# A change to a kernel

A Trainium2 kernel in raw Bass. Each change is traced through the code before it is run; then its result is given, and at the end why.

## The inputs

From the reference program:

~~~python
D_MODEL = 2048
BATCH = 1
SEQ = 512
DEPTH = 1
D_MIX = D_MODEL
NSA_HEADS = 8
NSA_KV_HEADS = 2
NSA_GROUP = NSA_HEADS // NSA_KV_HEADS
NSA_HEAD_DIM = 128
NSA_WIDTH = NSA_HEADS * NSA_HEAD_DIM
NSA_KV_WIDTH = NSA_KV_HEADS * NSA_HEAD_DIM
CMP_BLOCK = 32
CMP_STRIDE = 16
SLC_BLOCK = 64
SLC_TOP_N = 16
WINDOW = 512
SLC_QBLK = 64
WIN_QBLK = 128
RWKV_WIDTH = D_MIX - NSA_WIDTH
RWKV_HEAD_DIM = 64
RWKV_HEADS = RWKV_WIDTH // RWKV_HEAD_DIM
DECAY_LORA = 64
AAA_LORA = 64
SHIFT_COLS = 3 * RWKV_WIDTH + DECAY_LORA + AAA_LORA
NUM_BUCKETS = 32
MAX_DISTANCE = 1024
NORM_EPS = 1e-6
RWKV_GN_EPS = 64e-5
COL_Q = NSA_WIDTH
COL_KV = 6 * NSA_KV_WIDTH
COL_GATE = 3 * NSA_HEADS
COL_ZA = NSA_WIDTH
COL_ZB = RWKV_WIDTH
IN_COLS = COL_Q + COL_KV + COL_GATE + COL_ZA + SHIFT_COLS + COL_ZB
DEPTH_2 = 2
CHUNK = 64
Q_BLOCK = 128
N_MIXERS = 2
EPS = 1e-6
A_HEADS = 16
A_NOPE = 128
A_ROPE = 64
A_QK = A_NOPE + A_ROPE
A_V = 128
A_Q_LORA = 512
A_KV_LORA = 512
A_WIDTH = A_HEADS * A_V
def setup_inputs(seed=0):
    out = dict(first_inputs(seed))
    for name, value in second_inputs(seed + 1).items():
        if name != "x":
            out[name + "_2"] = value
    return out
def setup_inputs(seed=0):
    import zlib
    import numpy as np
    out = dict(_drawn_inputs(seed))
    spreads = {}
    factors = {'cmp_pos_k': 8.0,
     'rwkv_ln_b': 3.672,
     'a_norm_2': 8.0,
     'a_q_norm_2': 8.0,
     'a_kv_norm_2': 8.0,
     'a_q_gain_2': 8.0,
     'a_k_gain_2': 8.0,
     'b_norm_2': 4.89,
     'b_q_gain_2': 8.0,
     'b_k_gain_2': 8.0,
     'b_lambda_q2_2': 36.07,
     'b_lambda_k2_2': 9.693,
     'b_subln_2': 178.058,
     'b_lambda_q1_2': 2.824,
     'b_lambda_k1_2': 5.071}
    for name, (base, spread) in spreads.items():
        noise = np.random.default_rng([zlib.crc32(name.encode()), seed]).standard_normal(out[name].shape)
        drawn = base * np.exp(spread * noise) if base else spread * noise
        out[name] = __import__('jax').numpy.asarray(drawn.astype(out[name].dtype))
    for name, factor in factors.items():
        out[name] = (out[name] * factor).astype(out[name].dtype)
    return out
~~~

## The kernel

This version passes the check below. Parts that the changes do not touch are left out, as marked.

~~~python
from contextlib import ExitStack, contextmanager
import numpy as np
import concourse.bass as bass
from concourse import mybir
F32 = mybir.dt.float32
F32R = mybir.dt.float32r
I32 = mybir.dt.int32
ALU = mybir.AluOpType
ACT = mybir.ActivationFunctionType
AX = mybir.AxisListType.X
P = 128
T = 512
# ... lines 13 to 21 left out
RW = 1024
NPAIR = RW // P
# ... lines 24 to 118 left out
class Kernel:
    def __init__(self, nc, ctx, dram):
# ... lines 121 to 125 left out
        self.XH = self.sb("XH", [P, KT, T], F32R)
        at.append(aligned(nc))
        self.XL = self.sb("XL", [P, KT, T], F32R)
# ... lines 129 to 132 left out
        self.C = self.sb("C", [P, nconst])
# ... lines 134 to 138 left out
        self.PSB = [ctx.enter_context(nc.psum_tensor(f"PS{i}", [P, T], F32)) for i in range(8)]
        self.PROJ = nc.dram_tensor("proj_scratch", [NPROJ, P, T], F32).ap()
        self.RESD = nc.dram_tensor("residual_scratch", [KT, P, T], F32).ap()
        self.MIXD = [nc.dram_tensor(f"mixed_scratch_{x}", [KT, P, T], F32).ap() for x in ("hi", "lo")]
# ... lines 143 to 159 left out
    def sb(self, name, shape, dt=F32):
        return self.ctx.enter_context(self.nc.sbuf_tensor(name, shape, dt))
    def sem(self, name):
        if self.scoped is None:
            return self.ctx.enter_context(self.nc.semaphore(name))
        self.scoped.append(self.nc.alloc_semaphore(name=name))
        return self.scoped[-1]
# ... lines 167 to 176 left out
    def prm(self, name, i=0):
        return self.PRM[:, bass.ds(i + PC[name], 1)]
# ... lines 179 to 187 left out
def f32(ap):
    return ap.bitcast(F32)
# ... lines 190 to 213 left out
def start(k, st, res_out):
    nc, d, B, C = k.nc, k.d, k.PSB, k.c
# ... lines 216 to 241 left out
    def low(engine, c, done):
        engine.tensor_tensor(k.XL[:, c, :], TM[c % 4], f32(k.XH[:, c, :]), ALU.subtract).then_inc(done, 1)
    with nc.Block() as block:
# ... lines 245 to 271 left out
        def _(pe):
# ... lines 273 to 279 left out
                        last = nc.tensor.transpose(TURN[g][:, c * P:(c + 1) * P], X[:, b, (4 * g + c) * P:(4 * g + c + 1) * P], C("ident"))
                    last.then_inc(turned, 1)
            pe.wait_ge(g_in, 16)
            nc.tensor.transpose(ROWB[:, 0:NG1], rows[0:NG1, 0, :], C("ident")[0:NG1, 0:NG1]).then_inc(g_t, 1)
# ... lines 284 to 295 left out
                last = nc.tensor.transpose(TURN[0][:, b * P:(b + 1) * P], rows[:, b, :], C("ident"))
# ... lines 297 to 299 left out
        def _(act):
# ... lines 301 to 306 left out
            def to_high(c):
                act.wait_ge(scaled, c + 1)
                A(k.XH[:, c, :], TM[c % 4], ACT.Copy).then_inc(high, 1)
# ... lines 310 to 328 left out
        def _(dve):
            V = nc.vector
            def factor(b):
# ... lines 332 to 334 left out
                V.tensor_scalar(DG[:, b, :], C("ident"), R4[:, b:b + 1], None, ALU.mult).then_inc(diag, 1)
            def scale(c):
# ... lines 337 to 341 left out
                V.scalar_tensor_tensor(out=TM[c % 4], in0=k.RES[:, c, :], scalar=k.prm("pre_g", c), in1=RSB[:, :], op0=ALU.mult, op1=ALU.mult).then_inc(scaled, 1)
# ... lines 343 to 376 left out
        self.by = {}
# ... lines 378 to 413 left out
    def matmuls(self, pe, n, bank, xh, xl, k0, start, stop, part=None):
# ... lines 415 to 507 left out
def nsa(k, st, tiles, ntile, res_out):
    nc, d = k.nc, k.d
    B, C = k.PSB, k.c
    room = Room(k, 8 * T)
    E = room.tiles(NH)
# ... lines 513 to 521 left out
    Z, EV, S = room.tiles(2), room.tiles(2), room.tiles(3)
# ... lines 523 to 540 left out
    h_mm, c_c, s_s, hb, o_mm, o_c = (k.sem("cmp_" + x) for x in ("hidden", "const", "sigmoid", "silu", "out", "copied"))
# ... lines 542 to 544 left out
    s_out, s_xh, s_xl, o_spill = (k.sem("nsa_" + x) for x in ("out", "hi", "lo", "spilled"))
    evac_d, a_sig, pair_in = k.sem("nsa_evacuated"), k.sem("nsa_sigmoid"), k.sem("nsa_pair_in")
# ... lines 547 to 565 left out
    with nc.Block() as block:
        @block.sync
        def _(sp):
# ... lines 569 to 584 left out
            def store(t):
                sp.wait_ge(evac_d, t + 1)
                j = features.index(t) % 2
                sp.dma_start(k.PROJ[tiles[t][1], :, :], EV[:, j, :]).then_inc(ev_out[j], 16)
            def spill(h):
                sp.wait_ge(s_xl, h + 1)
                for x in range(2):
                    sp.dma_start(k.MIXD[x][h, :, :], HL[:, x, :]).then_inc(o_spill, 16)
# ... lines 593 to 633 left out
            sp.wait_ge(o_spill, 32 * NH)
# ... lines 635 to 643 left out
        def _(pe):
            mm = nc.tensor.matmul
            def unit(u):
                t = u // 2
                if u % 2 == 0 and t >= 2:
                    pe.wait_ge(evac_d, t - 1)
# ... lines 650 to 661 left out
            def hidden(n):
                pe.wait_ge(w1_in, 32 * n + 32)
                pe.wait_ge(pos_c, n + 1)
                pe.wait_ge(evac_d, 2 * n + 2)
                if n:
                    pe.wait_ge(hb, 1)
# ... lines 668 to 670 left out
            def compressed(n):
                pe.wait_ge(hb, n + 1)
# ... lines 673 to 681 left out
            def turned_values(n):
                pe.wait_ge(evac_d, (where[VS0], where[VS0 + 1], where[VW0], where[VW0 + 1], where[G0])[n] + 1)
# ... lines 684 to 690 left out
                    last = nc.tensor.transpose(B[2 + n % 2][:, tb * P:tb * P + rows], src[0:rows, tb * P:(tb + 1) * P], C("ident")[0:rows, 0:rows])
                last.then_inc(v_t, 1)
            def scores(n):
# ... lines 694 to 700 left out
                if n % NI == 0:
                    pe.wait_ge(evac_d, where[Q0 + h] + 1)
# ... lines 703 to 711 left out
                    last = nc.tensor.transpose(B[2 + n % 2][0:w, kb * P:(kb + 1) * P], S[:, n % 3, kb * P:kb * P + w], C("ident"))
# ... lines 713 to 751 left out
        def _(act):
            A = nc.scalar.activation
            def silu(n):
                act.wait_ge(c_c, n + 1)
                if n:
                    act.wait_ge(hb, 1)
                A(SIGM, B[4][:, 0:NG], ACT.Sigmoid, bias=CST).then_inc(s_s, 1)
            def sigmoid(t):
# ... lines 760 to 762 left out
                if kind == "gates":
                    A(TM[0:NGATE, :], bank[0:NGATE, :], ACT.Sigmoid).then_inc(a_sig, 1)
# ... lines 765 to 768 left out
                A(Z[:, h % 2, :], bank[:, :], ACT.Sigmoid).then_inc(a_sig, 1)
# ... lines 770 to 783 left out
            def high(h):
                act.wait_ge(s_out, h + 1)
                if h:
                    act.wait_ge(o_spill, 32 * h)
# ... lines 788 to 817 left out
        def _(dve):
            V = nc.vector
            TTn, STT, TS = V.tensor_tensor, V.scalar_tensor_tensor, V.tensor_scalar
            def evac(t):
# ... lines 822 to 847 left out
                else:
                    dve.wait_ge(a_sig, sigmoids.index(t) + 1)
                    if kind == "gates":
                        V.tensor_copy(TM[0:NGATE, :], TM[0:NGATE, :]).then_inc(evac_d, 1)
                    else:
                        z = Z[:, (c - ZA0) % 2, :]
                        TTn(z, bank, z, ALU.mult).then_inc(evac_d, 1)
                    return
                V.tensor_copy(out, bank).then_inc(evac_d, 1)
# ... lines 857 to 863 left out
            def hidden(n):
# ... lines 865 to 872 left out
                STT(out=HB, in0=B[4][:, 0:NG], scalar=CST, in1=SIGM, op0=ALU.add, op1=ALU.mult).then_inc(hb, 1)
# ... lines 874 to 887 left out
            def bias(n):
# ... lines 889 to 898 left out
                STT(out=S[:, j, 0:w], in0=B[n % 2][:, 0:w], scalar=SCALE, in1=bb, op0=ALU.mult, op1=ALU.add).then_inc(s_b, 1)
# ... lines 900 to 914 left out
            def output(h):
                dve.wait_ge(s_pv, 3 * h + 3)
                dve.wait_ge(evac_d, where[ZA0 + h] + 1)
# ... lines 918 to 954 left out
class Marks:
    def __init__(self, k, tag, **order):
        self.order = {e: {n: j + 1 for j, n in enumerate(names)} for e, names in order.items()}
        self.sem = {e: k.sem(f"{tag}_{e}") for e in order}
        self.n = {e: len(names) for e, names in order.items()}
        self.next = dict.fromkeys(order, 0)
    def wait(self, eng, i, *steps):
        for s in steps if i >= 0 else ():
            e, name = s.split(".")
            eng.wait_ge(self.sem[e], i * self.n[e] + self.order[e][name])
    def did(self, instruction, e, name):
        assert self.order[e][name] == self.next[e] % self.n[e] + 1, (e, name, self.next[e] % self.n[e])
        self.next[e] += 1
        instruction.then_inc(self.sem[e], 1)
def rwkv(k, st, tiles, first, OU):
# ... lines 970 to 978 left out
    AR = k.STG
# ... lines 980 to 990 left out
    SQ = take(T)
    VB = SQ
# ... lines 993 to 998 left out
    OMK = take(NPAIR)
    QT, Y = take(T), take(T)
    EV = room.tiles(2)
    NL = len(LEVELS)
    C, B = k.c, k.PSB
# ... lines 1004 to 1007 left out
    N = Marks(k, "rwkvp",
              pe=["zw", "za", "ss", "rk", "tV", "tB", "tK", "tA", "bs"],
              act=["sgw", "sqk", "sga", "root", "rb", "ew", "ewi", "ewp", "am", "tokV", "tokB", "tokK", "tokA"],
              dve=["z0", "dr", "mr", "dk", "mk", "dv", "mv", "nmax", "nrec", "scan", "lp", "kn", "ba", "bt", "kp", "kt", "at", "rt", "bo", "wc", "bon"])
    G = Marks(k, "rwkvg", pe=["g0", "g1", "g2", "g3", "lm"], dve=["gb0", "gb1", "gb2", "gb3", "t0a", "tt0a", "t0b"])
    S = Marks(k, "rwkvs",
              pool=[f"lot{l}" for l in levels],
              pe=[f"{x}{h}{l}" for l in levels[:-1] for x in "xt" for h in halves] + ["uv"] + [f"{x}{h}{NL - 1}" for x in "xt" for h in halves] + ["pt0", "pt1", "gt0", "h0", "gt1", "h1", "q", "y"] + [f"s{c}" for c in range(1, NCH - 1)] + ["yf"],
              act=[f"xc{h}{l}" for l in levels for h in halves] + ["uvc", "ptc0", "ptc1"],
              dve=[f"ta{h}{l}" for l in levels for h in halves] + ["gti", "hb", "qt"] + [f"su{c}" for c in range(1, NCH - 1)])
    E = Marks(k, "rwkvy", pe=["cen", "var", "vt"], act=["yy", "sqy", "yc", "vsqrt", "vb", "xh"], dve=["ve", "vrec", "yn", "yb", "yz", "xl"])
# ... lines 1019 to 1025 stand in the diff
    PRE = 4
    NU = 2 * len(tiles)
    W0 = NU
    OUTB = out_banks(k)
# ... lines 1030 to 1035 stand in the diff
        return first + PRE + sum(NT[:i]) + j if j < NT[i] else None
    def stored(eng, t):
        m = t - first
        eng.wait_ge(s_store[m % 2], 16 * (m // 2) + 16)
    def blk(b):
        return slice(b * P, (b + 1) * P)
# ... lines 1042 to 1049 left out
    with nc.Block() as block:
        @block.sync
        def _(sp):
            def load(i):
# ... lines 1054 to 1057 left out
                for n, c0 in enumerate((R0, K0, V0)):
                    sp.dma_start(IN[:, n, 1:T + 1], k.PROJ[c0 + i, :, :]).then_inc(ld, 16)
                for e, w in ((0, "rwkv_w2"), (1, "rwkv_a2")):
                    sp.dma_start(W2[rows(e), :], d[w][0, :, i * P:(i + 1) * P]).then_inc(ld, 16)
            def gate(i):
                E.wait(sp, i - 1, "dve.xl")
                if 1 <= i <= NPAIR - KEPT:
# ... lines 1065 to 1070 stand in the diff
                sp.dma_start(k.PROJ[tiles[t][1], :, :], EV[:, m, :]).then_inc(s_store[m], 16)
            def spill(i):
                E.wait(sp, i, "dve.xl")
                for x, buf in enumerate((SQ, Z)):
                    sp.dma_start(k.MIXD[x][NPAIR + i, :, :], buf).then_inc(o_spill, 16)
# ... lines 1076 to 1080 left out
            for i in range(NPAIR):
                if i + 1 < NPAIR:
                    load(i + 1)
                for j in range(4):
# ... lines 1085 to 1088 left out
                    if j == 1 and 2 <= i < NPAIR - KEPT + 2:
                        spill(i - 2)
                    if j == 2 and tile(i, 0) is not None:
                        store(tile(i, 0))
                    if j == 3 and i:
                        gate(i - 1)
# ... lines 1095 to 1108 stand in the diff
        @block.gpsimd
        def _(pool):
            for i in range(NPAIR):
                for l in levels:
                    if l == 1:
                        G.wait(pool, i, "dve.gb3")
                        S.wait(pool, i - 1, f"pe.x1{NL - 1}")
                    elif l > 2:
# ... lines 1117 to 1119 left out
        def _(pe):
# ... lines 1121 to 1132 left out
            def piece(i, j):
                u = unit(i, j // 2)
                if u is None:
                    return
                t = u // 2
                if u % 2 == 0 and j % 2 == 0 and t > first:
                    pe.wait_ge(evac_d, t - first)
# ... lines 1140 to 1151 stand in the diff
                if j % 2 == 0 and j:
                    pe.wait_ge(evac_d, j // 2)
                st.matmuls(pe, u, B[FBK], k.XHT, k.XLT, 8 * (u % 2), u % 2 == 0, u % 2 == 1)
            def decays(i, e):
                if e == 0:
# ... lines 1157 to 1160 left out
                    N.wait(pe, i - 1, "act.tokA")
# ... lines 1162 to 1164 left out
            def key_sums(i):
# ... lines 1166 to 1168 left out
                for b in range(TB):
                    last = mm(B[6 if i else 5][:, 2 * b:2 * b + 2], SQN[:, blk(b)], C("cmask"), start=True, stop=True)
                N.did(last, "pe", "ss")
            def key_roots(i):
                N.wait(pe, i, "act.rb")
                S.wait(pe, i - 1, "act.uvc")
                for b in range(TB):
                    last = nc.tensor.transpose(B[7][:, blk(b)], RB[:, blk(b)], C("ident"))
# ... lines 1177 to 1182 left out
            def bs_turned(i):
                E.wait(pe, i - 2, "dve.yn")
# ... lines 1185 to 1192 left out
            def gram(i, g):
                if g < 2:
                    S.wait(pe, i - 1, ("dve.gti", "dve.hb")[g])
# ... lines 1196 to 1202 left out
            def lower(i):
                S.wait(pe, i - 1, "dve.qt")
                G.did(each(range(NCH), lambda c, e: mm(B[0][rows(e), tok(c)], AR[rows(e), 0, tok(c)], SQN[rows(e), tok(c)], start=True, stop=True)), "pe", "lm")
            def products(i, l):
                for h in halves:
                    S.wait(pe, i, f"pool.lot{l}")
                    if l == 1:
                        G.wait(pe, i, "dve.t0b")
                        S.wait(pe, i - 1, "dve.qt", f"dve.su{NCH - 2}")
# ... lines 1212 to 1228 left out
            def solved(i):
                S.wait(pe, i, "act.uvc")
                N.wait(pe, i, "act.tokA")
                for h in halves:
                    S.wait(pe, i, f"dve.ta{h}{NL - 1}")
                    S.did(each(range(HC), lambda c, e: mm(B[h][rows(e), blk(c)], TT[rows(e), h, 1, c, :], TOK[rows(e), 0:2, HC * h + c, :], start=True, stop=True)), "pe", f"pt{h}")
# ... lines 1235 to 1254 left out
            def state(i, c):
                S.wait(pe, i, "dve.hb" if c == 1 else f"dve.su{c - 1}")
                prev = HB[:, 0, :] if c == 1 else ST[:, c, :]
                S.did(each((c,), lambda c, e: mm(B[1][rows(e), 0:CH], GTI[rows(e), c, :], prev[rows(e), :], start=True, stop=True)), "pe", f"s{c}")
            def from_state(i):
                S.wait(pe, i, "dve.qt", f"dve.su{NCH - 2}")
# ... lines 1261 to 1263 left out
                S.did(each(range(1, NCH), one), "pe", "yf")
            def centred(i):
                E.wait(pe, i, "act.yy")
                if i + 1 < NPAIR:
# ... lines 1268 to 1273 stand in the diff
                for b in range(TB):
                    last = mm(B[5][:, 2 * b:2 * b + 2], SQ[:, blk(b)], C("cmask"), start=True, stop=True)
                E.did(last, "pe", "var")
            def out_roots(i):
# ... lines 1278 to 1286 stand in the diff
            ahead(2)
            decays(0, 1)
            key_sums(0)
            ahead(3)
            key_roots(0)
# ... lines 1292 to 1299 left out
                gram(0, g)
            lower(0)
            ahead(6)
            ahead(7)
            for i in range(NPAIR):
# ... lines 1305 to 1316 stand in the diff
                    if l == 1 and tail:
                        centred(i - 1)
                    if l in (2, 3) and more:
                        decays(i + 1, l - 2)
                    if l == 3 and tail:
# ... lines 1322 to 1344 left out
                    ks_turned(i + 1)
                    as_turned(i + 1)
                from_state(i)
                if more:
                    bonus_sums(i + 1)
# ... lines 1350 to 1362 stand in the diff
        def _(act):
            A = nc.scalar.activation
            act.wait_ge(w_m, 2)
            A(TW[0:64, :], TW[0:64, :], ACT.Tanh).then_inc(w_t, 1)
            def gates(i, e):
                if e == 0:
# ... lines 1369 to 1371 left out
                    N.did(A(LW, B[6][:, :], ACT.Sigmoid, bias=k.prm("w0", i)), "act", "sgw")
                else:
                    N.wait(act, i, "pe.za")
                    N.did(A(AS, B[6][:, :], ACT.Sigmoid, bias=k.prm("a0", i)), "act", "sga")
# ... lines 1376 to 1378 left out
            def sigmoid(t):
# ... lines 1380 to 1385 left out
                A(EV[:, m % 2, :], B[FBK][:, :], ACT.Sigmoid).then_inc(a_sig, 1)
            def squares(i):
# ... lines 1388 to 1390 left out
                N.did(A(SQN, M[:, 1, :], ACT.Square, scale=k.prm("k_k", i)), "act", "sqk")
# ... lines 1392 to 1399 left out
            def exps(i):
# ... lines 1401 to 1405 left out
                N.did(A(L, AS, ACT.Identity, scale=k.prm("k_a", i), bias=OMK[:, i:i + 1]), "act", "am")
# ... lines 1407 to 1410 left out
            def out_copy(i):
                S.wait(act, i, "pe.yf")
                E.wait(act, i - 1, "act.xh", "dve.xl")
                E.did(A(Y, B[5][:, :], ACT.Copy), "act", "yy")
            def out_squares(i):
                E.wait(act, i, "pe.cen")
                E.wait(act, i - 1, "pe.vt")
                if 1 <= i <= NPAIR - KEPT:
                    act.wait_ge(o_spill, 32 * i)
                E.did(A(SQ, B[7][:, :], ACT.Square), "act", "sqy")
                E.did(A(Y, B[7][:, :], ACT.Copy), "act", "yc")
# ... lines 1422 to 1424 left out
            def out_spread(i):
                E.wait(act, i, "dve.vrec", "pe.var")
                E.did(A(VB.rearrange("p (b e f) -> p b e f", b=TB, e=2), wide(RQ[:, 2, :, :]), ACT.Copy), "act", "vb")
            def high(i):
                E.wait(act, i, "dve.yz")
                if i < NPAIR - KEPT:
                    E.wait(act, i, "pe.vt")
                    x = r32(SQ)
                else:
                    act.wait_ge(st.s_used, NU)
                    x = k.XH[:, i + NPAIR, :]
                E.did(A(x, Y, ACT.Copy), "act", "xh")
# ... lines 1437 to 1457 left out
            for i in range(NPAIR):
# ... lines 1459 to 1481 left out
                S.wait(act, i - 1, "pe.pt1")
# ... lines 1483 to 1514 left out
        def _(dve):
            V = nc.vector
            TTn, STT, TS = V.tensor_tensor, V.scalar_tensor_tensor, V.tensor_scalar
# ... lines 1518 to 1521 left out
            STT(out=TW, in0=M[:, 0, :], scalar=k.prm("mu", 24), in1=WA[:, 1:T + 1], op0=ALU.mult, op1=ALU.add).then_inc(w_m, 1)
            TS(OMK, k.PRM[:, PC["k_a"]:PC["k_a"] + NPAIR], -1.0, 1.0, ALU.mult, ALU.add).then_inc(w_m, 1)
# ... lines 1524 to 1528 left out
            def mixed(i, n):
# ... lines 1530 to 1540 left out
                N.did(STT(out=M[:, n, :], in0=DT, scalar=k.prm("mu", i + mu), in1=IN[:, n, 1:T + 1], op0=ALU.mult, op1=ALU.add), "dve", "m" + x)
# ... lines 1542 to 1552 left out
            def unit_keys(i):
                N.wait(dve, i, "pe.rk")
                N.did(STT(out=KK, in0=M[:, 1, :], scalar=k.prm("k_k", i), in1=B[7][:, :], op0=ALU.mult, op1=ALU.mult), "dve", "kn")
# ... lines 1556 to 1566 left out
            def removals(i):
# ... lines 1568 to 1570 left out
                N.did(STT(out=AR[:, 0, :], in0=KK, scalar=-1.0, in1=EWP, op0=ALU.mult, op1=ALU.mult), "dve", "at")
            def queries(i):
                S.wait(dve, i - 1, "dve.qt")
                G.wait(dve, i - 1, "pe.g3")
                N.did(TTn(AR[:, 1, :], M[:, 0, :], EW, ALU.mult), "dve", "rt")
            def bonus(i):
                N.wait(dve, i, "dve.at")
                N.did(STT(out=EWP, in0=M[:, 0, :], scalar=k.prm("r_k", i), in1=M[:, 1, :], op0=ALU.mult, op1=ALU.mult), "dve", "bo")
# ... lines 1579 to 1583 left out
            def gram(i):
# ... lines 1585 to 1591 left out
                S.wait(dve, i - 1, "pe.pt1")
# ... lines 1593 to 1608 left out
            def state_inputs(i):
                S.wait(dve, i, "pe.gt1")
                S.did(TTn(GTI, B[2][:, :].rearrange("p (c f) -> p c f", f=CH), eye(NCH), ALU.add), "dve", "gti")
# ... lines 1612 to 1614 left out
                S.did(TTn(HB, B[3][:, :].rearrange("p (c f) -> p c f", f=CH), WC2[i % 2].unsqueeze(2).broadcast_to([P, NCH, CH]), ALU.mult), "dve", "hb")
                S.wait(dve, i, "pe.q")
                S.did(TTn(QT, B[0][:, :], AR[:, 1, :], ALU.add), "dve", "qt")
            def state(i, c):
                S.wait(dve, i, f"pe.s{c}")
                if c == 1:
                    S.wait(dve, i, "dve.hb")
                S.did(STT(out=ST[:, c + 1, :], in0=B[1][:, 0:CH], scalar=WC2[i % 2][:, c:c + 1], in1=HB[:, c, :], op0=ALU.mult, op1=ALU.add), "dve", f"su{c}")
            def out_means(i):
                E.wait(dve, i, "pe.var")
                E.did(TS(RQ[:, 2, :, :], B[5][:, 0:2 * TB].rearrange("p (b e) -> p b e", e=2), 1.0 / 64, GN_EPS, ALU.mult, ALU.add), "dve", "ve")
            def out_recip(i):
                E.wait(dve, i, "act.vsqrt")
# ... lines 1628 to 1634 stand in the diff
            def out_gated(i):
                E.wait(dve, i, "dve.yb")
                dve.wait_ge(z_in, i * 16 + 16)
                E.did(TTn(Y, Y, Z, ALU.mult), "dve", "yz")
            def low(i):
                E.wait(dve, i, "act.xh")
                hi, lo = (SQ, r32(Z)) if i < NPAIR - KEPT else (f32(k.XH[:, i + NPAIR, :]), k.XL[:, i + NPAIR, :])
                E.did(TTn(lo, Y, hi, ALU.subtract), "dve", "xl")
# ... lines 1643 to 1645 left out
            def evac(t):
# ... lines 1647 to 1651 left out
                if tiles[t][0] == "zb":
                    dve.wait_ge(a_sig, sigmoids.index(t) + 1)
                    TTn(ev, bank, ev, ALU.mult).then_inc(evac_d, 1)
                else:
                    if m >= 2:
                        dve.wait_ge(s_store[m % 2], 16 * (m // 2))
                    V.tensor_copy(ev, bank).then_inc(evac_d, 1)
# ... lines 1659 to 1688 left out
            for i in range(NPAIR):
                more, tail = i + 1 < NPAIR, i > 0
# ... lines 1691 to 1744 left out
            i = NPAIR - 1
# ... lines 1746 to 1753 left out
class Angles:
# ... lines 1755 to 1804 left out
        self.step(dve, V.tensor_scalar(KF, ANG, -float(np.pi), TWO_PI, ALU.is_lt, ALU.mult))
        self.step(dve, V.tensor_tensor(ANG, ANG, KF, ALU.add))
        self.step(dve, V.tensor_scalar(out, ANG, 3.1415925, -3.1415925, ALU.min, ALU.max))
    def sines(self, act):
        act.wait_ge(self.s_step, 10 + 2 * 12 + 1)
# ... lines 1810 to 1816 stand in the diff
def mixed_out(k, st, OU, angles):
    nc = k.nc
    Y = k.AR[:, 8 * T:24 * T].rearrange("p (c t) -> p c t", t=T)
    SQ, ACC = k.STG, k.AR[:, 30 * T:31 * T]
    OUTB = out_banks(k)
    W0 = OU[0, 0]
    EPSC, RT4 = k.AR[:, ARENA - 8:ARENA - 7], k.AR[:, ARENA - TB:ARENA]
    SUM, RSB = k.PSB[1], k.PSB[4]
    m_evac, m_sq, m_acc, x_in, m_eps, m_sum, m_root, m_rec, m_diag = (k.sem("mix_" + x) for x in (
        "evacuated", "square", "added", "res_in", "eps", "summed", "root", "recip", "diagonal"))
# ... lines 1827 to 1829 left out
    with nc.Block() as block:
# ... lines 1831 to 1838 left out
        def _(pe):
# ... lines 1840 to 1845 left out
            for j, x in enumerate((ACC, SQ[:, 1, :])):
# ... lines 1847 to 1857 left out
        def _(act):
            for n in range(KT):
# ... lines 1860 to 1864 left out
                nc.scalar.activation(SQ[:, n % 2, :], Y[:, n, :], ACT.Square).then_inc(m_sq, 1)
# ... lines 1866 to 1883 left out
        def _(dve):
            nc.vector.memset(EPSC, EPS).then_inc(m_eps, 1)
            for n in range(KT):
# ... lines 1887 to 1889 left out
                nc.vector.tensor_copy(Y[:, n, :], OUTB[n % 4][:, :]).then_inc(m_evac, 1)
# ... lines 1891 to 1906 left out
            nc.vector.tensor_tensor(SQ[:, 0, :].rearrange("p (b t) -> p b t", t=P), k.c("ident").unsqueeze(1).broadcast_to([P, TB, P]), RT4.unsqueeze(2).broadcast_to([P, TB, P]), ALU.mult).then_inc(m_diag, 1)
# ... lines 1908 to 1941 left out
def latent(k, st, units, res_out):
    nc, d = k.nc, k.d
    B, C = k.PSB, k.c
# ... lines 1945 to 1956 left out
    QRG, KR, SQ, SWS = tiles(2), tiles(2), tiles(3), take(T)
# ... lines 1958 to 1969 left out
    Y = k.AR[:, 8 * T:24 * T].rearrange("p (c t) -> p c t", t=T)
# ... lines 1971 to 1974 left out
    SQO, ACC = k.STG, KPR
# ... lines 1976 to 1982 left out
    N = Marks(k, "mlap",
              pe=["k0", "k1", "kn", "rk0", "rk1", "qr", "qn0", "sw", "qn1", "qrs", "qns"],
              act=["sk0", "sk1", "rootk", "sqr", "sq0", "sq1", "rootq"],
              dve=["ck0", "ck1", "meank", "reck", "dg0", "dg1", "kg0", "kr0", "kg1", "kr1", "qg", "cq0", "sws", "qc", "qa", "cq1", "meanr", "meanq", "recq", "rq"])
    V_ = Marks(k, "mlav", pe=["a", "b"], act=["a", "b"])
    S = Marks(k, "mlas", pe=[f"s{u}" for u in steps], dve=[f"{x}{u}{e}" for u in steps for e in heads for x in "bm"], act=[f"x{u}{e}" for u in steps for e in heads])
    R = Marks(k, "mlat", dve=[f"{x}{u}{e}" for u in steps for e in heads for x in "rp"], pe=[f"t{u}{e}" for u in steps for e in heads], act=[f"c{u}{e}" for u in steps for e in heads])
    for i in range(NP):
        st.by[KU[i]] = lambda eng, i=i: N.wait(eng, i, "pe.k1")
        st.by[QRU[i]] = lambda eng, i=i: N.wait(eng, i, "pe.qr")
        st.by[QNU[i]] = lambda eng, i=i: N.wait(eng, i, "pe.qn1")
        st.by[VU[i]] = lambda eng, i=i: V_.wait(eng, i, "pe.b")
    O = Marks(k, "mlao", pe=["v0", "v1"], dve=["o0", "o1", "lo"], act=["hi"])
    kp_q, kp_s, kp_m, kp_c, gk = (k.sem("kpe_" + x) for x in ("square", "step", "mul", "sums", "gains"))
    a_evac, a_sig, a_sq, a_sum, a_mean, a_root, a_rec, a_norm, a_hi, a_lo = (k.sem("lat_" + x) for x in (
# ... lines 1998 to 2005 left out
    o_spill, x_back = k.sem("mla_out_spilled"), k.sem("mla_x_back")
    rt_in, rt_out = ([k.sem(f"mla_res_{x}{j}") for j in range(6)] for x in ("in", "out"))
    o_evac, o_sq, o_hi, o_lo, o_acc = (k.sem("mla_out_" + x) for x in ("evacuated", "square", "high", "low", "added"))
    def rows(e):
        return slice(64 * e, 64 * e + 64)
    def blk(b):
        return slice(b * P, (b + 1) * P)
# ... lines 2013 to 2016 left out
    def spilled(i):
        return 4 <= i < NP - 2
    NSPILL = NP - 6
    with nc.Block() as block:
        @block.sync
        def _(sp):
# ... lines 2023 to 2025 left out
            def gates(i):
                if i >= 2:
                    O.wait(sp, i - 2, "dve.lo")
                    if spilled(i - 2):
                        sp.wait_ge(o_spill, 32 * (i - 5))
# ... lines 2031 to 2035 left out
            def spill(i):
                O.wait(sp, i, "dve.lo")
                for x, buf in enumerate((HI, Z[i % 2])):
                    sp.dma_start(k.MIXD[x][slot(i):slot(i) + 2, :, :].rearrange("c p t -> p c t"), buf).then_inc(o_spill, 16)
            def back():
                V_.wait(sp, NP - 1, "pe.b")
                sp.wait_ge(o_spill, 32 * NSPILL)
                for x in halves:
                    sp.dma_start(f32(k.RESR[:, 8 * x:8 * x + 2 * NSPILL, :]), k.MIXD[x][0:2 * NSPILL, :, :].rearrange("c p t -> p c t")).then_inc(x_back, 16)
# ... lines 2045 to 2094 left out
        def _(pe):
            mm = nc.tensor.matmul
            ident = C("ident")
# ... lines 2098 to 2184 left out
            def out_unit(n, h, part=None):
                if h == 1 and n < 3:
                    if n == 0:
                        N.wait(pe, NP - 1, "dve.meanq")
                        O.wait(pe, 3, "dve.lo")
                    else:
                        V_.wait(pe, NP - 1, f"act.{'ab'[n - 1]}")
                elif h == 1:
                    pe.wait_ge(o_evac, n - 2)
                elif n == 0 and part == 0:
                    pe.wait_ge(x_back, 32)
                elif n == 0 and part == 1:
                    O.wait(pe, NP - 1, "dve.lo")
                st.matmuls(pe, OU[n, h], OBK[n % 3], *XO[h], 0, h == 1, h == 0, part)
# ... lines 2199 to 2292 left out
        def _(act):
# ... lines 2294 to 2327 left out
            def high(i):
                O.wait(act, i, "dve.o1")
                if spilled(i):
                    if spilled(i - 1):
                        act.wait_ge(o_spill, 32 * (i - 4))
# ... lines 2333 to 2346 left out
            def sigmoid(t):
# ... lines 2348 to 2351 left out
                A(SG[g % 2], GT[:, g % 2, :], ACT.Sigmoid).then_inc(a_sig, 1)
# ... lines 2353 to 2360 left out
            def square_and_high(n):
                act.wait_ge(h_add, n + 1)
                A(k.XHT[n], k.RES[:, n, :], ACT.Copy, scale=k.prm("a_norm", n)).then_inc(h_hi, 1)
# ... lines 2364 to 2428 left out
            for n in range(KT):
# ... lines 2430 to 2436 left out
                A(NHI[n], RT[n % 6], ACT.Copy, scale=k.prm("b_norm", n)).then_inc(o_hi, 1)
# ... lines 2438 to 2447 left out
        def _(dve):
            V = nc.vector
            TTn, STT, TS = V.tensor_tensor, V.scalar_tensor_tensor, V.tensor_scalar
# ... lines 2451 to 2538 left out
            def out_low(n):
                dve.wait_ge(o_hi, n + 1)
                STT(out=NLO[n], in0=RT[n % 6], scalar=k.prm("b_norm", n), in1=f32(NHI[n]), op0=ALU.mult, op1=ALU.subtract).then_inc(o_lo, 1)
# ... lines 2542 to 2548 left out
            def gated(t):
                g = t - KPE_TILE - 1
                dve.wait_ge(a_sig, g + 1)
                TTn(GT[:, g % 2, :], GT[:, g % 2, :], SG[g % 2], ALU.mult).then_inc(a_gate, 1)
            def residual(n):
                STT(out=Y[:, n, :], in0=Y[:, n, :], scalar=k.prm("post_g", n), in1=OB[:, :], op0=ALU.mult, op1=ALU.mult).then_inc(h_y, 1)
            def residual_add(n):
                dve.wait_ge(h_y, n + 1)
                TTn(k.RES[:, n, :], k.RES[:, n, :], Y[:, n, :], ALU.add).then_inc(h_add, 1)
            def residual_low(n):
                dve.wait_ge(h_hi, n + 1)
                STT(out=k.XLT[n], in0=k.RES[:, n, :], scalar=k.prm("a_norm", n), in1=f32(k.XHT[n]), op0=ALU.mult, op1=ALU.subtract).then_inc(h_lo, 1)
# ... lines 2561 to 2566 left out
            def normed(x):
# ... lines 2568 to 2572 left out
                for c in range(4 * x, 4 * x + 4):
                    STT(out=RAW[:, c, :], in0=RAW[:, c, :], scalar=k.prm(("q_norm", "kv_norm")[x], c % 4), in1=RN, op0=ALU.mult, op1=ALU.mult).then_inc(a_norm, 1)
# ... lines 2575 to 2578 left out
            def rotary_key_gain():
                dve.wait_ge(kp_q, 1)
                TS(KPR, KPR, k.prm("k_gain", 1), None, ALU.mult).then_inc(kp_s, 1)
# ... lines 2582 to 2596 left out
            TTn(GK, k.prm("k_gain", 0), k.prm("q_gain", 0), ALU.mult).then_inc(gk, 1)
# ... lines 2598 to 2677 left out
NFIRST = 5
# ... lines 2679 to 2692 left out
def layer3(k, st, units, carry):
    nc, d = k.nc, k.d
    B, C = k.PSB, k.c
    HALF = range(2)
    NS = 2 * TB
    XH, XL, ACC = carry
# ... lines 2699 to 2716 left out
    SQ, HL = tiles(2, 2), tiles(4, 2)
# ... lines 2718 to 2739 left out
    a_kroot, a_exp, a_pt, a_sq, a_root, a_rs, a_sig, a_os, a_oroot, a_hi, a_lam, a_oc = (s("d_act_" + x) for x in (
        "key_roots", "exps", "pt", "squares", "roots", "norm", "sigmoid", "out_squares", "out_root", "out_high", "lambda", "out_copied"))
    o_spill, x_back, rt_in = s("d_out_spilled"), [s(f"d_x_back{j}") for j in range(3)], [s(f"d_res_in{j}") for j in range(4)]
# ... lines 2743 to 2746 left out
    def blk(b):
        return slice(b * P, (b + 1) * P)
# ... lines 2749 to 2757 left out
    with nc.Block() as block:
        @block.sync
        def _(sp):
# ... lines 2761 to 2764 left out
            def spill(b):
                sp.wait_ge(v_lo, 2 * b + 2)
                for x in HALF:
                    sp.dma_start(OUTD[x][2 * b:2 * b + 2, :, :].rearrange("c p t -> p c t"), HL[:, 2 * x:2 * x + 2, :]).then_inc(o_spill, 16)
# ... lines 2769 to 2773 left out
            sp.wait_ge(o_spill, 32 * (BH - 2))
            for hi, g in BACK:
                st.used(sp, U0 + NPU - (1 if g == 2 else 2))
                lo = f32(k.ARR[:, 4 * g:4 * g + 4, :])
                for x, X in enumerate((f32(hi), lo)):
                    sp.dma_start(X, OUTD[x][4 * g:4 * g + 4, :, :].rearrange("c p t -> p c t")).then_inc(x_back[g], 16)
# ... lines 2780 to 2800 left out
        def _(pe):
# ... lines 2802 to 2808 left out
            def scores(a, u):
                if u == 0:
                    pe.wait_ge(v_key, 2 * a + 2)
                for c in HALF:
                    if nth(a, u):
                        pe.wait_ge(v_bias, 2 * nth(a, u) - 1 + c)
                    mm(SB[c][:, :], QN[a % 2][:, c, blk(u)], KN[a % 2][:, c, :], start=True, stop=True).then_inc(p_scores, 1)
# ... lines 2816 to 2820 left out
                    last = nc.tensor.transpose(TBK[:, blk(b)], S_[:, nth(a, u) % 3, 0, blk(b)], C("ident"))
# ... lines 2822 to 2846 left out
            def sums(p, n, x0, done):
# ... lines 2848 to 2856 left out
                last.then_inc(done, 1)
# ... lines 2858 to 2863 left out
            def value_unit(p, u):
                for c in HALF:
                    if u == 0:
                        pe.wait_ge(v_evac, evacs(p, 2 + c))
                    last = st.tokens(pe, U0 + 16 * p + 8 + u, FB[c], (2 * c, 2 * c + 1), XH, XL, 4 * u, u == 0, u == 3)
# ... lines 2869 to 2872 left out
            def row_norm():
                mm(OB[0][:, :], C("ones"), ACC, start=True, stop=True).then_inc(p_rs, 1)
                for b in range(TB):
                    last = mm(OB[1][:, b:b + 1], ACC[:, blk(b)], C("ones", 0, 1), start=True, stop=True)
                last.then_inc(p_rs, 1)
            def out_unit(n, h, part=None):
                if h == 0 and part != 1:
                    if n < 2:
                        pe.wait_ge(x_back[0], 32)
                        pe.wait_ge(v_evac, NPU // 2 + n - 1)
                    elif n < 4:
                        pe.wait_ge(v_o, 2 * (BH - 1))
                    elif n == 4:
                        pe.wait_ge(a_oroot, BH)
                    else:
                        pe.wait_ge(v_evac, NPU // 2 + n - NFIRST + 1)
                if h == 0 and n == 0 and part == 1:
                    pe.wait_ge(x_back[1], 32)
                if h == 1 and n == 0:
                    pe.wait_ge(x_back[2], 32)
                    pe.wait_ge(v_lo, 2 * BH)
                st.matmuls(pe, OU[n, h], OUB[n % NFIRST], XH, XL, 8 * h, h == 0, h == 1, part)
            def out_turned(n):
# ... lines 2896 to 2898 left out
                for b in range(TB):
                    last = nc.tensor.transpose(TBK[:, blk(b)], OT[n % 2][:, blk(b)], C("ident"))
# ... lines 2901 to 2938 left out
                    turned(a, 3)
            a, b = BH - 1, BH - 2
            scores(a, 0)
            values(b)
            scores(a, 1)
# ... lines 2944 to 2960 stand in the diff
                    out_unit(n, 0)
                out_unit(n, 1)
                if n:
                    out_turned(n - 1)
# ... lines 2965 to 2971 left out
        def _(act):
# ... lines 2973 to 2980 left out
            def copy(a, u):
# ... lines 2982 to 2986 left out
                Ac(PT[:, :, blk(u)], TBK[:, :].rearrange("p (b t) -> p b t", t=P), ACT.Copy).then_inc(a_pt, 1)
# ... lines 2988 to 3004 left out
            def sigmoid(p, j):
# ... lines 3006 to 3008 left out
                Ac(SG[:, j, :], Z[p % 2][:, j, :], ACT.Sigmoid).then_inc(a_sig, 1)
# ... lines 3010 to 3018 left out
            def high(b):
                for j in HALF:
                    act.wait_ge(v_oz, 2 * b + j + 1)
                    if b >= BH - 2:
                        st.used(act, U0 + NPU - 1)
                        x = XH[2 * b + j]
                    else:
                        if b:
                            act.wait_ge(o_spill, 32 * b)
# ... lines 3028 to 3037 left out
            for p in range(BH):
                a, b, m = p - 1, p - 2, U0 + 16 * p + 3
                st.split_high(act, m)
                if p:
                    sigmoid(p - 1, 1)
# ... lines 3043 to 3119 left out
        def _(dve):
            V = nc.vector
            TTn, STT, TS = V.tensor_tensor, V.scalar_tensor_tensor, V.tensor_scalar
            for j in HALF:
                TTn(LM[:, j:j + 1], k.prm("lam", 2 * j), k.prm("lam", 2 * j + 1), ALU.mult).then_inc(v_lam, 1)
            V.memset(LM[:, 6:7], EPS).then_inc(v_lam, 1)
            TTn(LM[:, 7:8], k.prm("bq_gain"), k.prm("bk_gain"), ALU.mult).then_inc(v_lam, 1)
# ... lines 3127 to 3178 left out
            def gate(p, c):
                dve.wait_ge(a_sig, 2 * p + c + 1)
                z = Z[p % 2][:, c, :]
                TTn(z, z, SG[:, c, :], ALU.mult).then_inc(v_gate, 1)
            def bias(a, u):
# ... lines 3184 to 3188 left out
                for c in HALF:
                    dve.wait_ge(p_scores, 2 * g + c + 1)
                    STT(out=S_[:, g % 3, c, :], in0=SB[c][:, :], scalar=RQ[a % 2][:, c * TB + u:c * TB + u + 1], in1=DM[:, u, :], op0=ALU.mult, op1=ALU.subtract).then_inc(v_bias, 1)
# ... lines 3192 to 3197 left out
            def difference(a, u):
# ... lines 3199 to 3208 left out
                STT(out=x, in0=S_[:, g % 3, 1, :], scalar=MX[:, 24 + j:25 + j], in1=x, op0=ALU.mult, op1=ALU.add).then_inc(v_prob, 1)
# ... lines 3210 to 3217 left out
            def keys(p):
                for c in HALF:
                    dve.wait_ge(v_dg, 2 * p + c + 1)
                    x = KN[p % 2][:, c, :]
                    STT(out=x, in0=x, scalar=LM[:, 7:8], in1=SQ[:, c, :], op0=ALU.mult, op1=ALU.mult).then_inc(v_key, 1)
            def output(b):
# ... lines 3224 to 3227 left out
                for j in HALF:
                    STT(out=TM[:, j, :], in0=ob(b)[j][:, :], scalar=k.prm("subln", j), in1=RS, op0=ALU.mult, op1=ALU.mult).then_inc(v_o, 1)
                for j in HALF:
                    dve.wait_ge(v_o, 2 * b + j + 1)
                    STT(out=TM[:, j, :], in0=TM[:, j, :], scalar=1.0 - LAM_INIT, in1=Z[b % 2][:, j, :], op0=ALU.mult, op1=ALU.mult).then_inc(v_oz, 1)
            def low(b):
                for j in HALF:
                    dve.wait_ge(a_hi, 2 * b + j + 1)
                    if b >= BH - 2:
                        TTn(XL[2 * b + j], TM[:, j, :], f32(XH[2 * b + j]), ALU.subtract).then_inc(v_lo, 1)
                    else:
                        TTn(r32(HL[:, 2 + j, :]), TM[:, j, :], HL[:, j, :], ALU.subtract).then_inc(v_lo, 1)
            def out_evac(n):
# ... lines 3241 to 3244 left out
                TTn(OT[n % 2], OUB[n % NFIRST][:, :], RT[n % 4], ALU.add).then_inc(v_evac, 1)
# ... lines 3246 to 3338 left out
    last = diff_units(st, dram["b_w_in_2"][0, :, :], dram["b_w_out_2"][0, :, :])
# ... lines 3340 to 3351 left out
def dump(k):
    nc = k.nc
    o = k.sem("dumped")
    with nc.Block() as block:
        @block.sync
        def _(sp):
            sp.dma_start(k.d["out"][0, :, :].rearrange("(a b) n -> a (b n)", a=P), (k.RES if k.dump_res else f32(k.XH[:, :, :]))[:, :, :].rearrange("p k t -> p (k t)")).then_inc(o, 16)
# ... lines 3359 to 3371 left out
~~~

## The check

Each version is built for the chip and then run in the instruction-level simulator with its race detector on. The run must end, and the outputs must be finite and agree with the reference within bounds. A version can fail by a data race, a semaphore race, a deadlock, NaN or inf, wrong values, a read of memory that it has not written, or a refusal by the build. The simulator fills memory that was never written with NaN and refuses most reads of bytes that still belong to an earlier tile.

## Change 1, to the kernel above

~~~diff
--- before.py
+++ after.py
@@ -1019,7 +1019,8 @@
     w_m, w_t, col_zero = k.sem("rwkv_lora_mixed"), k.sem("rwkv_lora_tanh"), k.sem("rwkv_col_zero")
     ld, z_in = k.sem("rwkv_in"), k.sem("rwkv_z_in")
     s_store = [k.sem(f"rwkv_stored{j}") for j in range(2)]
-    evac_d, a_sig, o_spill, x_back, xa_back = (k.sem("rwkv_" + x) for x in ("evacuated", "sigmoid", "spilled", "x_back", "xa_back"))
+    evac_d, a_sig, o_spill, x_back = (k.sem("rwkv_" + x) for x in ("evacuated", "sigmoid", "spilled", "x_back"))
+    xa_back = [k.sem(f"rwkv_xa_back{j}") for j in range(2)]
     FBK = 4
     KEPT = 3
     NT = [2, 2, 2, 2, 2, 2, 1, 0]
@@ -1030,6 +1031,8 @@
     assert first + PRE + sum(NT) == len(tiles)
     where = {c: t for t, (_, c, _) in enumerate(tiles)}
     sigmoids = [t for t in range(first, len(tiles)) if tiles[t][0] == "zb"]
+    def root_bank(i):
+        return B[6] if i + 2 < NPAIR else B[7]
     def unit(i, j):
         return 2 * (first + PRE + sum(NT[:i])) + j if j < 2 * NT[i] else None
     def tile(i, j):
@@ -1065,6 +1068,9 @@
                     sp.wait_ge(o_spill, 32 * i)
                 stored(sp, where[ZB0 + i])
                 sp.dma_start(Z, k.PROJ[ZB0 + i, :, :]).then_inc(z_in, 16)
+            def back(x, a, b, done):
+                X_ = (k.XH, k.XL)[x]
+                sp.dma_start(f32(X_[:, a:b, :]), k.MIXD[x][a:b, :, :].rearrange("c p t -> p c t")).then_inc(done, 16)
             def store(t):
                 sp.wait_ge(evac_d, t - first + 1)
                 m = (t - first) % 2
@@ -1095,14 +1101,21 @@
                 if i == NPAIR - 2:
                     sp.wait_ge(st.s_used, NU)
                     sp.wait_ge(o_spill, 32 * (NPAIR - KEPT))
-                    for a, b, back in ((0, NPAIR, xa_back), (NPAIR, 2 * NPAIR - KEPT, x_back)):
-                        for x, X_ in enumerate((k.XH, k.XL)):
-                            sp.dma_start(f32(X_[:, a:b, :]), k.MIXD[x][a:b, :, :].rearrange("c p t -> p c t")).then_inc(back, 16)
+                    back(0, 0, 4, xa_back[0])
+                    S.wait(sp, i, "pe.pt1")
+                    back(1, 0, 4, xa_back[0])
+                    S.wait(sp, i, "pe.y")
+                    back(0, 4, NPAIR, xa_back[1])
+                    S.wait(sp, i, "pe.s4")
+                    back(1, 4, NPAIR, xa_back[1])
             for u in range(W0 + 4, W0 + 7):
                 st.load(sp, u)
+            S.wait(sp, NPAIR - 1, "pe.x12")
+            back(0, NPAIR, 2 * NPAIR - KEPT, x_back)
+            S.wait(sp, NPAIR - 1, "pe.x14")
+            back(1, NPAIR, 2 * NPAIR - KEPT, x_back)
             gate(NPAIR - 1)
             st.load(sp, W0 + 7)
-            sp.wait_ge(xa_back, 32)
             sp.wait_ge(x_back, 32)
             for m in range(2):
                 sp.wait_ge(s_store[m], 16 * ((len(tiles) - first + 1 - m) // 2))
@@ -1140,12 +1153,15 @@
                 st.matmuls(pe, u, B[FBK], k.XHT, k.XLT, 8 * (u % 2), u % 2 == 0, u % 2 == 1, j % 2)
             def out_half(n, part):
                 i = NPAIR - 1
+                if n == 0:
+                    pe.wait_ge(xa_back[part], 32)
                 if part == 0:
                     if n == 0:
-                        pe.wait_ge(xa_back, 32)
                         pe.wait_ge(evac_d, len(tiles) - first)
+                    elif n == 1:
+                        N.wait(pe, i, "act.tokA")
                     else:
-                        S.wait(pe, i, ("dve.qt", "dve.gti", "dve.hb")[n - 1])
+                        S.wait(pe, i, ("dve.gti", "dve.hb")[n - 2])
                 st.matmuls(pe, OU[n, 0], OUTB[n], k.XHT, k.XLT, 0, True, False, part)
             def ahead(j):
                 u = 2 * first + j
@@ -1268,6 +1284,7 @@
                     N.wait(pe, i + 1, "dve.bon")
                 else:
                     S.wait(pe, i, "act.uvc")
+                    E.wait(pe, i - 1, "dve.yn")
                 E.did(mm(B[7][:, :], C("cen"), Y, start=True, stop=True), "pe", "cen")
             def variances(i):
                 E.wait(pe, i, "act.sqy")
@@ -1278,9 +1295,11 @@
                 E.wait(pe, i, "act.vb")
                 if i + 2 < NPAIR:
                     N.wait(pe, i + 2, "dve.nmax")
+                elif i + 1 < NPAIR:
+                    S.wait(pe, i + 1, "act.uvc")
                 E.wait(pe, i - 1, "dve.yn")
                 for b in range(TB):
-                    last = nc.tensor.transpose(B[6][:, blk(b)], VB[:, blk(b)], C("ident"))
+                    last = nc.tensor.transpose(root_bank(i)[:, blk(b)], VB[:, blk(b)], C("ident"))
                 E.did(last, "pe", "vt")
             ahead(1)
             decays(0, 0)
@@ -1305,12 +1324,14 @@
                 more, tail = i + 1 < NPAIR, i > 0
                 piece(i, 0)
                 piece(i, 1)
+                if not more:
+                    out_half(0, 0)
                 for l in levels:
                     products(i, l)
                     if l > 1:
                         piece(i, l)
                     if not more and l in (2, 4):
-                        out_half(0, l // 2 - 1)
+                        out_half(l // 2 - 1, 2 - l // 2)
                     sums(i, l)
                     if l == 4:
                         value_scores(i)
@@ -1350,13 +1371,12 @@
                     for g in range(4):
                         gram(i + 1, g)
                     lower(i + 1)
-            out_half(1, 0)
+            out_half(1, 1)
             centred(NPAIR - 1)
-            out_half(1, 1)
+            out_half(2, 0)
             variances(NPAIR - 1)
-            out_half(2, 0)
+            out_half(2, 1)
             out_roots(NPAIR - 1)
-            out_half(2, 1)
             for part in range(2):
                 out_half(3, part)
         @block.scalar
@@ -1628,7 +1648,7 @@
                 E.did(V.reciprocal(RQ[:, 2, :, :], RQ[:, 3, :, :]), "dve", "vrec")
             def out_normed(i):
                 E.wait(dve, i, "pe.vt")
-                E.did(STT(out=Y, in0=Y, scalar=k.prm("ln_w", i), in1=B[6][:, :], op0=ALU.mult, op1=ALU.mult), "dve", "yn")
+                E.did(STT(out=Y, in0=Y, scalar=k.prm("ln_w", i), in1=root_bank(i)[:, :], op0=ALU.mult, op1=ALU.mult), "dve", "yn")
             def out_bonus(i):
                 E.wait(dve, i, "dve.yn")
                 E.did(STT(out=Y, in0=Y, scalar=k.prm("ln_b", i), in1=BON2[i % 2], op0=ALU.add, op1=ALU.add), "dve", "yb")
@@ -1810,7 +1830,7 @@
         for x in (self.SIN, self.COS):
             self.k.nc.scalar.activation(x, x, ACT.Sin).then_inc(self.s_sine, 1)
 def out_banks(k):
-    return [k.PSB[j] for j in (4, 0, 2, 3)]
+    return [k.PSB[j] for j in (4, 6, 2, 3)]
 def first_out_units(st, w):
     order = [(n, 0) for n in range(4)] + [(n, 1) for n in range(4)] + [(n, h) for n in range(4, KT) for h in range(2)]
     return {(n, h): st.add(w, n * P, 8 * h, 8) for n, h in order}
@@ -2944,17 +2964,18 @@
             turned(a, 0)
             out_sums(b)
             scores(a, 2)
+            out_unit(0, 0, 0)
             turned(a, 1)
             scores(a, 3)
+            out_unit(1, 0, 0)
             turned(a, 2)
-            out_unit(0, 0, 0)
+            out_unit(0, 0, 1)
             turned(a, 3)
-            out_unit(1, 0, 0)
+            out_unit(1, 0, 1)
             values(a)
-            out_unit(0, 0, 1)
+            out_unit(2, 0)
             out_sums(a)
-            out_unit(1, 0, 1)
-            for n in range(2, NFIRST):
+            for n in range(3, NFIRST):
                 out_unit(n, 0)
             for n in range(KT):
                 if n >= NFIRST:
~~~

### Trace

1. Hunks, in order.
 - Semaphores: `xa_back` becomes two semaphores.
 - `root_bank(i)`: B[6] for i ≤ 5, B[7] for i = 6, 7 (NPAIR = 8).
 - SP: helper `back(x, a, b, done)`. At i = 6 there are four DMAs, chunks 0:4 and 4:8 of XH and XL, interleaved with waits on pe.pt1, pe.y and pe.s4. Chunks 8:13 move behind the loads of W0+4..W0+6, with waits on x12 and x14. The final `wait_ge(xa_back, 32)` goes.
 - `out_half`: waits `xa_back[part]` for n = 0, and tokA, gti, hb for n = 1, 2, 3.
 - `centred`: adds dve.yn(i-1) for the last pair. `out_roots`: adds act.uvc(i+1) for i = 6 and writes `root_bank(i)`.
 - PE order: halves (0,0) before the levels, (0,1) at l = 2, (1,0) at l = 4, then (1,1), (2,0), (2,1), (3,0), (3,1).
 - `out_normed` reads `root_bank(i)`. `out_banks` becomes 4, 6, 2, 3.
 - layer3: output units 0 and 1 move forward, and unit (2,0) moves before `out_sums(a)`.

2. `xa_back` counts. `back(0,0,4,xa_back[0])` and `back(1,0,4,xa_back[0])` add 16 each, and PE waits for 32. The pair 4:8 does the same on `xa_back[1]`. A DMA's data is known landed only at the full count, and 32 is reachable only when both have finished, so no intermediate value is used. n = 0 waits on both semaphores in parts 0 and 1, and later n follow on the same PE queue. Dropping SP's final wait leaves PE's waits inside the same block.

3. Does part 0 read only chunks 0..3? The body of `matmuls` is left out. The old calls pass the same `part` with k0 = 0 and 8 chunks, so halves of four fit. The `piece` calls also use j % 2 as part. This is consistent, though the line is not printed.

4. Overwriting XH and XL: SP still runs `wait_ge(st.s_used, NU)` before the first `back`. Chunks 8:13 do not meet the chunks 13, 14, 15 that `high` and `low` write for i = 5, 6, 7. MIXD[8..12] is spilled for pairs 0..4, and `wait_ge(o_spill, 160)` stands before it. The last of these is spill(4), issued at i = 6, j = 1, ahead of the wait.

5. Can SP's new waits at i = 6 close a cycle? PE must reach s4 of pair 6. `load(7)` is issued at the head of SP's iteration 6, and gate(5) at j = 3 of the same iteration. gate(6) falls in iteration 7 and serves `out_gated(6)`, which needs vt(6), itself in PE's iteration 7. Nothing printed before s4(6) needs it. The names exist: `s{c}` runs over 1..6 for 512/64 = 8 chunks, and pt1 and y are in the list. x12 and x14 require level 4 to lie in levels[:-1]. LEVELS is left out, but pieces at every l > 1 and a separate uv after levels[:-1] fit.

6. Late SP queue: loads W0+4..6, x12, x14, gate(7), load W0+7. If a load waits until PE has used the unit four back, W0+6 needs (2,1) used. PE runs (2,1) before `out_roots(7)`, and gate(7) feeds only `out_gated(7)`, which comes after vt(7). (1,1), centred(7), (2,0), variances(7) and (2,1) need no z. No cycle.

7. Bank 4 for (0,0) at the head of iteration 7: `evac_d >= len(tiles) - first` requires every tile evacuated. NT[6] = 1 and NT[7] = 0, so the last tile's pieces are in iteration 6. The DVE call order is left out. That iteration's copies are fed by PE work already issued, as far as printed.

8. Bank 6 for (1,0) at l = 4 of iteration 7. Other users: zw and za (read by sgw, sga), key sums (nmax), the turned tokens, and vt(≤5). `decays(i, 0)` waits for act.tokA(i-1) before writing B[6], which marks tokA as the last reader of a pair. The new wait is `N.wait(pe, 7, "act.tokA")`. vt(5) in B[6] is read by yn(5), and `bs_turned(7)` waits `E.wait(pe, i - 2, "dve.yn")` = yn(5). vt(6) would have collided with the open group in bank 6, and `root_bank(6)` sends it to B[7]. If gram used bank 6, pool's lot1 waits gb3 and products wait lot1, earlier in PE order.

9. Bank 7 for vt(6). Occupants: cen(6), read by sqy and yc; uv(7), read by uvc; then vt(6). `out_roots(6)` waits vb(6), and ACT's counter gives yc before vb. It also waits uvc(7). Is uv(7) issued before that point? `value_scores` is at l = 4. `variances` must precede out_roots, and the block opening at l = 3 is where it appears to begin. For i + 2 < 8, out_roots also needs nmax(i+2), whose key sums follow the decays issued at l = 2, 3. So out_roots most likely lies after `value_scores` in PE order. Its call is left out.

10. ACT side: might ACT run high(6) before uvc(7)? That would cycle through yn(6), vt(6) and uvc(7). ACT's loop is left out; pairs before the last already wait for uvc in `key_roots`. No printed line shows such an order.

11. Bank 7 afterwards: cen(7) waits uvc(7) and the new yn(6), so the only reader of vt(6) has ended. vt(7) follows vb(7), after yc(7). yn(7) reads `root_bank(7)` = B[7], where PE wrote it. Writer and reader agree for i = 5 (B[6]), 6 and 7.

12. Banks 2 and 3: `("dve.gti", "dve.hb")[n - 2]` gives gti for bank 2 and hb for bank 3, the readers of B[2] and B[3] as `state_inputs` prints. Bank 0 no longer takes an output, so qt is not needed.

13. `mixed_out` reads `OUTB[n % 4]` through the same function, with SUM in bank 1 and RSB in bank 4. Bank 6 meets neither. Whether the Angles code touches PSUM is left out; its printed steps are on SBUF views.

14. Weights: (0,0) is now needed before the levels of iteration 7. W0 = NU follows the two units of iteration 6, so a four-per-iteration preparation would have it ready. The preparation calls are left out.

15. layer3, a = 7, b = 6. Unit (0,0,0) waits `x_back[0]` and `v_evac >= NPU//2 - 1`. `o_spill` covers pairs up to 5, whose output precedes the tail. bias(7,3) needs S_ slot g % 3 freed by turned(7,0), already issued. Unit (1,0,0) comes after scores(a,3).

16. Unit (2,0) before `out_sums(7)`: its guard is v_o ≥ 14, both reads of output(6). values(7) is issued earlier and cannot share the bank, since the old code wrote (2,0) under the same guard while output(7) was still to come. Nor can the sums bank be OUB[2], because a_oroot guards only n = 4. Output(6) depends on out_sums(6), issued long before. ACT and DVE order against the weight splits is left out.

17. Weighing: counts, banks and readers close in every printed line. The riskiest new access is vt(6) in bank 7 between uv(7) and cen(7), closed by `S.wait(pe, i + 1, "act.uvc")` and `E.wait(pe, i - 1, "dve.yn")`. What remains is a possible deadlock from the omitted ACT and DVE orders, in iteration 7 or the layer3 tail. The forecast is a pass.

Verdict before the run: it passes the check (chance of passing: 79 in 100).

### Result

The version passed the check. It also gave the right result on a Trainium2 chip.

## Why change 1 passed

A near version failed with a semaphore race:

~~~text
SemaphoreRace: PE (I-11911) waits for semaphore $131 rwkv_xa_back >= 32, which can be met by SP (I-6665) (incremented it to 16), SP (I-6667) (incremented it to 32) and also by SP (I-6669) (incremented it to 48), SP (I-6671) (incremented it to 64): on hardware the wait may pass after either.
~~~

From that version to this one:

~~~diff
--- before.py
+++ after.py
@@ -1020,5 +1020,6 @@
     ld, z_in = k.sem("rwkv_in"), k.sem("rwkv_z_in")
     s_store = [k.sem(f"rwkv_stored{j}") for j in range(2)]
-    evac_d, a_sig, o_spill, x_back, xa_back = (k.sem("rwkv_" + x) for x in ("evacuated", "sigmoid", "spilled", "x_back", "xa_back"))
+    evac_d, a_sig, o_spill, x_back = (k.sem("rwkv_" + x) for x in ("evacuated", "sigmoid", "spilled", "x_back"))
+    xa_back = [k.sem(f"rwkv_xa_back{j}") for j in range(2)]
     FBK = 4
     KEPT = 3
@@ -1101,11 +1102,11 @@
                     sp.wait_ge(st.s_used, NU)
                     sp.wait_ge(o_spill, 32 * (NPAIR - KEPT))
-                    back(0, 0, 4, xa_back)
+                    back(0, 0, 4, xa_back[0])
                     S.wait(sp, i, "pe.pt1")
-                    back(1, 0, 4, xa_back)
+                    back(1, 0, 4, xa_back[0])
                     S.wait(sp, i, "pe.y")
-                    back(0, 4, NPAIR, xa_back)
+                    back(0, 4, NPAIR, xa_back[1])
                     S.wait(sp, i, "pe.s4")
-                    back(1, 4, NPAIR, xa_back)
+                    back(1, 4, NPAIR, xa_back[1])
             for u in range(W0 + 4, W0 + 7):
                 st.load(sp, u)
@@ -1154,5 +1155,5 @@
                 i = NPAIR - 1
                 if n == 0:
-                    pe.wait_ge(xa_back, 32 * part + 32)
+                    pe.wait_ge(xa_back[part], 32)
                 if part == 0:
                     if n == 0:
~~~

The weakest place is the split reload of XH and XL. Four DMAs bring back chunks 0:4 and 4:8 while PE starts unit (0,0) on the first half. In the near version all four incremented one `xa_back`, and `pe.wait_ge(xa_back, 32 * part + 32)` asked for 32 at part 0 although the total was 64.

The message shows that wait as reachable by I-6665 and I-6667, and also by I-6669 and I-6671. These are, in printed order, likely `back(0, 0, 4, ...)`, `back(1, 0, 4, ...)` and the two 4:8 calls. SP's waits on `pe.pt1`, `pe.y` and `pe.s4` follow PE's progress and never an earlier DMA's completion, so all four may be in flight. The Trainium skill's page on DMA says that engines finish independently, so two in-flight DMAs sharing a semaphore can fill each other's count. PE could then read chunks 0:4 before they land.

Here `back(0, 0, 4, xa_back[0])` and `back(1, 0, 4, xa_back[0])` are the only increments of `xa_back[0]`, and the 4:8 calls the only ones of `xa_back[1]`. `pe.wait_ge(xa_back[part], 32)` therefore waits for each semaphore's full total. The rule comes from the message and that page. The near version's effect on a chip was not run.

The trace in hindsight. The forecast was right. Step 2 decided it: 16 + 16 on each semaphore, a wait at the full 32, and later units following on the PE queue. One sentence of step 5 is too strong: `x12` and `x14` do not require level 4 to lie in levels[:-1], because the `pe` list of `S` also names `x{h}{NL - 1}`, so a last level of 4 would give `x14` too. The conclusion that the names exist stands.

Steps 3, 5, 6, 7, 8, 9, 10, 13, 14, 15 and 16 rested partly on left-out lines, among them: the body of `matmuls`, LEVELS, the place of `out_roots` in the PE loop, the ACT and DVE call orders and the weight preparation. The pass settles the deadlock doubts of steps 5, 6, 10 and 14 and the bank doubts of 8, 9 and 16 for the checker; the correct chip run shows no harm there. Step 17 named bank 7 as the riskiest access, while the near version failed at the counts that step 2 closed.

To carry over. When one reload is split into parts that a consumer awaits separately, check that each wait asks for the full total of its own semaphore, unless every DMA whose increment the wait does not count is ordered after that wait or after the completion of the DMAs that it counts.
